# A change to a kernel

A Trainium2 kernel in Tile. Each change is traced through the code before it is run; then its result is given, and at the end why.

## The inputs

From the reference program:

~~~python
D_MODEL = 1024
BATCH = 1
SEQ = 512
DEPTH = 2
GRID_W = 64
CTX_LEN = 256
HEAD_DIM = 64
ROPE_BASE = 10000.0
NORM_EPS = 1e-6
NEG_INF = -1e30
Q_BLOCK = 128
DIFF_HEADS = 4
DIFF_WIDTH = DIFF_HEADS * 2 * HEAD_DIM
NA_HEADS = 8
NA_WIDTH = NA_HEADS * HEAD_DIM
NA_MAX_ROWS = 8
NA_COLS = 16
AB_Q_COLS = DIFF_WIDTH + NA_WIDTH
AB_IN = 3 * DIFF_WIDTH + 3 * NA_WIDTH
AB_OUT = DIFF_WIDTH + NA_WIDTH
GQA_HEADS = 16
GQA_KV_HEADS = 4
GQA_GROUP = GQA_HEADS // GQA_KV_HEADS
SWA_WINDOW = 128
C_Q_COLS = GQA_HEADS * HEAD_DIM
C_KV_COLS = GQA_KV_HEADS * HEAD_DIM
C_IN = C_Q_COLS + 2 * C_KV_COLS
FFN_HIDDEN = (8 * D_MODEL + 3 * 256 - 1) // (3 * 256) * 256
N_EVEN = (DEPTH + 1) // 2
N_ODD = DEPTH // 2
kernel_name = "hybrid_diffattn_natten_swa_prefix_trunk"
_drawn_inputs = setup_inputs
def setup_inputs(seed: int = 0) -> dict:
    key = jax.random.key(seed)
    ks = jax.random.split(key, 19)
    nrm = lambda k, shape, std: jax.random.normal(k, shape, jnp.float32) * std
    D = D_MODEL
    return {
        'x': nrm(ks[0], (BATCH, SEQ, D), 1.0),
        'c': nrm(ks[1], (BATCH, D), 1.0),
        'ctx': nrm(ks[2], (BATCH, CTX_LEN, D), 1.0),
        'c_ctx': nrm(ks[3], (D,), 1.0),
        'ada_w': nrm(ks[4], (DEPTH, D, 6 * D), 0.5 * D ** -0.5),
        'ada_b': nrm(ks[5], (DEPTH, 6 * D), 0.02),
        'norm_g': 1.0 + nrm(ks[6], (DEPTH, 2, D), 0.01),
        'w_in_ab': nrm(ks[7], (N_EVEN, D, AB_IN), D ** -0.5),
        'w_out_ab': nrm(ks[8], (N_EVEN, AB_OUT, D), AB_OUT ** -0.5),
        'diff_lambda': nrm(ks[9], (N_EVEN, 4, HEAD_DIM), 0.1),
        'diff_sub_g': 1.0 + nrm(ks[10], (N_EVEN, 2 * HEAD_DIM), 0.01),
        'na_rpb': nrm(ks[11], (N_EVEN, NA_HEADS, 2 * NA_MAX_ROWS - 1, 2 * NA_COLS - 1), 0.1),
        'w_in_c': nrm(ks[12], (N_ODD, D, C_IN), D ** -0.5),
        'w_out_c': nrm(ks[13], (N_ODD, C_Q_COLS, D), C_Q_COLS ** -0.5),
        'attn_sinks': nrm(ks[14], (N_ODD, GQA_HEADS), 0.5),
        'ffn_w1': nrm(ks[15], (DEPTH, D, FFN_HIDDEN), D ** -0.5),
        'ffn_w3': nrm(ks[16], (DEPTH, D, FFN_HIDDEN), D ** -0.5),
        'ffn_w2': nrm(ks[17], (DEPTH, FFN_HIDDEN, D), FFN_HIDDEN ** -0.5),
        'final_g': 1.0 + nrm(ks[18], (D,), 0.01),
    }
def setup_inputs(seed=0):
    import zlib
    import numpy as np
    out = dict(_drawn_inputs(seed))
    spreads = {}
    factors = {'norm_g': 8.0,
     'diff_lambda': 8.0,
     'diff_sub_g': 21.95,
     'na_rpb': 8.0,
     'attn_sinks': 8.0,
     'final_g': 32.686}
    for name, (base, spread) in spreads.items():
        noise = np.random.default_rng([zlib.crc32(name.encode()), seed]).standard_normal(out[name].shape)
        drawn = base * np.exp(spread * noise) if base else spread * noise
        out[name] = jnp.asarray(drawn.astype(out[name].dtype))
    for name, factor in factors.items():
        out[name] = (out[name] * factor).astype(out[name].dtype)
    return out
~~~

## The kernel

This version passes the check below. Parts that the changes do not touch are left out, as marked.

~~~python
from contextlib import ExitStack, nullcontext
import concourse.bass as bass
import concourse.tile as tile
from concourse import mybir
from concourse._compat import with_exitstack
from concourse.masks import make_identity
F32 = mybir.dt.float32
F32R = mybir.dt.float32r
AF = mybir.ActivationFunctionType
ALU = mybir.AluOpType
AX = mybir.AxisListType
PSUM = bass.MemoryType.PSUM
P = 128
D = 1024
KT = D // P
NX = 512
NC = 256
NT = NX + NC
ROWS = 8
COLS = 64
HID = 2816
HT = HID // P
EPS = 1e-6
# ... lines 24 to 26 left out
def f32(ap):
    return ap.bitcast(F32)
# ... lines 29 to 56 left out
):
    nc = tc.nc
    const = ctx.enter_context(tc.tile_pool(name="const", bufs=1, reuse_waits="tile"))
    wpool = ctx.enter_context(tc.tile_pool(name="wpool", bufs=3, reuse_waits="tile"))
# ... lines 61 to 64 left out
    by_hand = ExitStack()
    by_hand.enter_context(tc.manual_schedule(engines={ENG.PE, ENG.DVE, ENG.Activation, ENG.Pool, ENG.SP}))
# ... lines 67 to 72 left out
    xr = [res_tile() for _ in range(KT)]
# ... lines 74 to 78 left out
    ones = const.tile([P, P], F32, name="ones")
    nc.vector.memset(ones, 1.0)
    epst = const.tile([P, 1], F32, name="epst")
# ... lines 82 to 93 left out
    mod = [const.tile([P, 6, 2, KT], F32, name=f"mod{l}") for l in range(2)]
    amod = [const.tile([P, 2, 2, KT], F32, name=f"amod{l}") for l in range(2)]
# ... lines 96 to 100 left out
        def add(self, src, kind="w", eng=None):
# ... lines 102 to 107 left out
            raw = self.pools["raw"]().tile([P, 1024], F32, tag="raw", name="raw")
            nc.sync.dma_start(raw if len(src.shape) == 2 else raw.rearrange("p (a n) -> p a n", a=src.shape[1]), src)
            return raw
        def request(self, upto):
            while len(self.raws) < min(upto, len(self.items)):
                src, kind, _ = self.items[len(self.raws)]
                if kind == "made":
                    self.raws.append([self.load(z) for z in src])
                    continue
                pool, tag = (self.pools["ada"], "ada") if kind == "ada" and self.pools.get("ada") else (wpool, "raw")
                raw = pool.tile([P, 1024], F32, tag=tag, name="raw")
                nc.sync.dma_start(raw, src)
                self.raws.append(raw)
# ... lines 121 to 144 left out
        def next(self, ahead=2, more=0):
            self.make(self.at + 1 + ahead)
            self.request(len(self.loaded) + more if more else min(self.at + 4, len(self.loaded) + 3))
            self.at += 1
            return self.loaded[self.at - 1]
        def part_tiles(self):
            pool = self.pools["parts"]()
            return [pool.tile([P, 1024], F32R, tag=z, name=z) for z in ("wh", "wl")]
# ... lines 153 to 158 left out
    S = Stream()
    def split(hi, lo, src, scale=1.0):
        nc.scalar.activation(hi, src, AF.Copy, scale=scale)
        return nc.vector.tensor_sub(lo, src, f32(hi))
    def split_by_dma(hi, lo, src):
        nc.scalar.activation(lo, src, AF.Copy, scale=-1.0)
        nc.gpsimd.dma_start(f32(lo), src, accum_op=ALU.add)
        nc.scalar.copy(hi, src)
    def mm3(ps, wh, wl, xh, xl, n=KT):
        for k in range(n):
            nc.tensor.matmul(ps, wh(k), xh(k), start=k == 0, stop=False)
            nc.tensor.matmul(ps, wh(k), xl(k), start=False, stop=False)
            end = nc.tensor.matmul(ps, wl(k), xh(k), start=False, stop=k == n - 1)
        return end
    def keep_busy(ps, n, after=None):
        for _ in range(n):
# ... lines 175 to 179 left out
    before = [None]
    def wo_slices(t, i):
        return [(lambda k, v=z.rearrange("p (i k m) -> p i k m", i=2, m=P)[:, i]: v[:, k, :]) for z in t]
# ... lines 183 to 190 left out
    def ada_out(sb, psum, pieces):
        pt = psum()
# ... lines 193 to 215 left out
        nc.vector.scalar_tensor_tensor(junk, raw, 1.0, cs[0], op0=ALU.mult, op1=ALU.mult, accum_out=col[:, 0])
        nc.vector.scalar_tensor_tensor(junk, raw, 1.0, cs[1], op0=ALU.mult, op1=ALU.mult, accum_out=col[:, 1])
# ... lines 218 to 220 left out
    class PoolMap:
        def __init__(self, **tags):
            self.tags = tags
        def tile(self, shape, dtype, tag, name, **kw):
            pool, t, bufs = self.tags[tag]
            return pool.tile(shape, dtype, tag=t, name=name, bufs=bufs)
    def act_tables(name, after):
        with tc.issue_after(after.ins):
            return nc.scalar.preload_act_table_set(name)
# ... lines 230 to 234 left out
    def rstd_of(ps, accs, dim, pool):
        n = accs[0].shape[-1]
        for i, a in enumerate(accs):
            nc.tensor.matmul(ps[:, 0:n], ones, a, start=i == 0, stop=i == len(accs) - 1)
        return rstd_from(ps, n, dim, pool)
    def rstd_from(ps, n, dim, pool):
        v = pool.tile([P, n], F32, tag="ns_v", name="ns_v")
        y = pool.tile([P, n], F32, tag="ns_y", name="ns_y")
        t = pool.tile([P, n], F32, tag="ns_t", name="ns_t")
        nc.scalar.activation(t, ps[:, 0:n], AF.Ln, bias=epst, scale=1.0 / dim)
        nc.vector.tensor_scalar(v, ps[:, 0:n], 1.0 / dim, EPS, op0=ALU.mult, op1=ALU.add)
        nc.scalar.activation(y, t, AF.Exp, scale=-0.5)
# ... lines 247 to 250 left out
    def sq_sum(xs, pool, apart=False):
        n = xs[0].shape[-1]
        accs = [pool.tile([P, n], F32, tag=f"ns_a{e}", name="ns_a") for e in range(2)]
        for k, xk in enumerate(xs):
            e = int(k in (1, 3, 5))
            if k < 2:
                nc.scalar.activation(accs[e], xk, AF.Square)
                continue
            sq = pool.tile([P, n], F32, tag="ns_s", name="ns_s", bufs=2)
            nc.scalar.activation(sq, xk, AF.Square)
            if apart and k == KT - 1:
                return accs + [sq]
            if e:
                nc.gpsimd.tensor_add(accs[e], accs[e], sq)
            else:
                nc.vector.tensor_add(accs[e], accs[e], sq)
        return accs
    hb = [hpool.tile([P, 2, NT], F32R, name=f"hb{k}") for k in range(KT)]
    hx, hc = [t[:, :, 0:NX] for t in hb], [t[:, :, NX:NT] for t in hb]
    def h_make(k, h, xk, r, l, i, v, pool):
        n = h.shape[-1]
        t = pool.tile([P, n], F32, tag="ns_h", name="ns_h", bufs=2)
        b = mod[l][:, 3 * i, v, k : k + 1]
        nc.vector.scalar_tensor_tensor(t, xk, amod[l][:, i, v, k : k + 1], r, op0=ALU.mult, op1=ALU.mult)
        act = nc.scalar.activation(h[:, 0, :], t, AF.Identity, bias=b, scale=1.0)
        h_made.append((act, nc.vector.scalar_tensor_tensor(h[:, 1, :], t, b, f32(h[:, 0, :]), op0=ALU.add, op1=ALU.subtract)))
        return act
    xh = lambda k: hx[k][:, 0, :]
    xl = lambda k: hx[k][:, 1, :]
    ch = lambda k: hc[k][:, 0, :]
    cl = lambda k: hc[k][:, 1, :]
# ... lines 282 to 295 left out
    def rope_of(ps, pool, t=None):
        if t is None:
            t = pool.tile([P, NX], F32, tag="rt", name="rt", bufs=2)
        u = pool.tile([P, NX], F32, tag="ru", name="ru", bufs=1)
        nc.vector.stream_shuffle(u, ps, mask=SWAP16)
# ... lines 301 to 304 left out
    def unbroken(products):
        last = None
        for f in products:
            with tc.issue_after(last.ins) if last else nullcontext(), tc.high_priority() if last else nullcontext():
                last = f()
# ... lines 310 to 328 left out
    def v_group(ps, g, w):
        for j in range(2):
            tt = 2 * g + j
            for k in range(KT):
                wh, wl = w[k // 4][0](k % 4), w[k // 4][1](k % 4)
# ... lines 334 to 358 left out
    def half(t, i):
        return t[:, 512 * i : 512 * i + 512]
    def pair_weights(l, p, pool):
        state = []
        def fn(raw):
            if raw:
                (a11, a12), (a21, a22) = ([half(z, i) for i in range(2)] for z in raw)
                sums = [pool.tile([P, 1024], F32, tag="sum", name="sum") for _ in range(2)]
                (s1, s3), (s2, s4) = ([half(z, i) for i in range(2)] for z in sums)
                def ready(n):
# ... lines 369 to 385 left out
        hi, lo = S.part_tiles()
# ... lines 387 to 408 left out
    def pair_weights0(p):
        raws, done = [], []
# ... lines 411 to 424 left out
                hi, lo = [small_parts[0].tile([P, 512], F32R, tag=t, name=t) for t in ("wh", "wl")]
# ... lines 426 to 434 left out
        hi, lo = S.part_tiles()
# ... lines 436 to 439 left out
        hi, lo = t[:, 0:1024], t[:, 1024:2048]
# ... lines 441 to 444 left out
        hi, lo = S.part_tiles()
# ... lines 446 to 489 left out
    with ExitStack() as st:
        sps = st.enter_context(tc.tile_pool(name="a_s", bufs=2, space=PSUM, reuse_waits="tile"))
        lin = st.enter_context(tc.tile_pool(name="a_lin", bufs=2, space=PSUM, reuse_waits="tile"))
        tps = st.enter_context(tc.tile_pool(name="a_t", bufs=2, space=PSUM, reuse_waits="tile"))
        linp = lambda: lin.tile([P, NX], F32, tag="lin", name="lin")
        tp = lambda shape=(P, 512): tps.tile(list(shape), F32, tag="t", name="t")
# ... lines 496 to 505 left out
        sp = st.enter_context(tc.tile_pool(name="a_stack", bufs=2, reuse_waits="tile"))
        rp = st.enter_context(tc.tile_pool(name="a_rope", bufs=1, reuse_waits="tile"))
        rbuf = rp.tile([P, 2 * NX], F32, name="rbuf")
        rt = [rbuf[:, 0:NX], rbuf[:, NX : 2 * NX]]
        def qk_tiles(u):
# ... lines 511 to 514 left out
            if u < 4:
                units[u]["k2"] = sp.tile([P, 2, NT], F32R, tag="k2", name="k2", bufs=1)
        def qk_x(u, key, ps):
            col = NC + 64 if key == "q" and u >= 4 else NC
            scale = -0.125 if key == "q" else 1.0
# ... lines 520 to 523 left out
        def qk_c(u, key, w):
            wh, wl = w
# ... lines 526 to 533 left out
        with ExitStack() as s0:
            p0 = s0.enter_context(tc.tile_pool(name="p0", bufs=1, reuse_waits="tile"))
# ... lines 536 to 546 left out
                    t = z.tile([P, 1024], F32, tag="raw" if z is wpool else "ada", name="raw")
# ... lines 548 to 551 left out
                raw = wpool.tile([P, 1024], F32, tag="raw", name="raw")
# ... lines 553 to 585 left out
                sb = p0.tile([P, NX], F32, tag="ns_t", name="ada_acc")[:, 0:256]
# ... lines 587 to 602 left out
                return [pool.tile([P, 1024], F32R, tag=t, name=t) for t in ("wh", "wl")] + [raw]
# ... lines 604 to 676 left out
            t = p0.tile([P, NX], F32, tag="ns_v", name="ns_a")
            accs = [t[:, NC * e : NC * e + NC] for e in range(2)]
            def c_sq(k):
# ... lines 680 to 682 left out
                sq = p0.tile([P, NX], F32, tag="ns_s", name="ns_s", bufs=2)[:, 0:NC]
# ... lines 684 to 725 left out
            nct = lambda tag: p0.tile([P, NX], F32, tag=tag, name=tag, bufs=2 if tag == "ns_s" else 1)[:, 0:NC]
# ... lines 727 to 729 left out
            rus = [rp.tile([P, NX], F32, tag="ru", name="ru", bufs=1), p0.tile([P, NX], F32, tag="ns_s", name="ru", bufs=2)]
# ... lines 731 to 739 left out
                t = p0.tile([P, NC], F32, tag="ns_h", name="ns_h", bufs=2)
# ... lines 741 to 754 left out
            for k in range(KT):
                for ps, w in ((pck, wk), (pcq, wq)):
                    wh, wl = (z.rearrange("p (k m) -> p k m", m=P)[:, k, :] for z in w[0:2])
# ... lines 758 to 773 left out
            lamt = p0.tile([P, 2 * NC], F32, tag="ns_s", name="lamt", bufs=2)[:, 0:NC].rearrange("p (a d) -> p a d", d=64)
            nc.gpsimd.dma_start(lamt, lam4)
            lprod = p0.tile([P, NX], F32, tag="ns_v", name="lprod")[:, 0:P].rearrange("p (a d) -> p a d", d=64)
# ... lines 777 to 800 left out
            def f(g):
                if g == 0:
                    d["w"] = vload()
                    vunits[u] = sp.tile([P, 6, 256], F32, tag="v", name="v")
                ps = linp().rearrange("p (t c) -> p t c", t=2)
                v_group(ps, g, d["w"])
                nc.scalar.copy(vunits[u][:, 2 * g : 2 * g + 2, :], ps)
# ... lines 808 to 810 left out
        def softmax_ctx(u):
            s = sp2((P, 2, 2, 256))
            if u < 4:
                q, k1, k2 = (units[u][z] for z in ("q", "k", "k2"))
# ... lines 815 to 838 left out
            return ap.tile([P, *n, P], F32, tag="pt", name="pt", bufs=1)
        turned = {}
        def diff_steps(u):
            at = ap.tile([P, NT], F32, tag="at", name="at")
            vc = slice((u % 2) * P, (u % 2) * P + P)
            steps = []
            def x_step(i):
                d = {}
                def a():
                    q, k1, k2 = (units[u][z] for z in ("q", "k", "k2"))
# ... lines 849 to 864 left out
                def b():
# ... lines 866 to 868 left out
                    pt = turned["d"]
# ... lines 870 to 891 left out
            def cb():
# ... lines 893 to 897 left out
                pt = pt_tile(4).rearrange("p (a b) c -> p a (b c)", b=2)
# ... lines 899 to 903 left out
                sq = ap.tile([P, NT], F32, tag="p", name="sn_q", bufs=5)
# ... lines 905 to 927 left out
        def na_steps(u):
            at = ap.tile([P, NT], F32, tag="at", name="at")
            hv = [slice(64 * (2 * (u % 2) + c), 64 * (2 * (u % 2) + c) + 64) for c in range(2)]
            steps = []
            def x_step(j):
# ... lines 933 to 938 left out
                def a():
                    qh, kh = heads_of(u)
                    ql = [lambda a, t=t: t[:, a, NC + P * j : NC + P * (j + 1)] for t in qh]
                    bias = nbs[j % 2]
# ... lines 943 to 964 left out
                def b():
# ... lines 966 to 968 left out
                    pt = turned["n"]
# ... lines 970 to 1025 left out
            def f(s_, k):
                if (s_, k) == (2, 0):
                    load_rows([tables, rbuf])
                junk = rp.tile([P, NX], F32, tag="ru", name="junk", bufs=1).bitcast(mybir.dt.bfloat16)
                raw = S.next()
                if s_ < 5:
                    return ada_rows(0, s_, k, [tables, rbuf], raw, junk)
                with tc.issue_after(last_sum[0].ins):
                    ada_rows(0, s_, k, [tables, rbuf], raw, junk)
# ... lines 1035 to 1047 left out
            def f():
                if m < KT - 1:
                    raw = ap.tile([P, NT], F32, tag="p", name="ar", bufs=5)
                    nc.sync.dma_start(raw, aT_dram[m])
                    parts = [(0, COLS, NC)]
                else:
                    raw = att0[m]
                    parts = [(0, COLS - 8, NC + 64), (COLS - 8, COLS, NC)]
                for c0, c1, a in parts:
                    z = [hx[m][:, i, :].rearrange("p (r c) -> p r c", r=ROWS)[:, :, c0:c1] for i in range(2)]
                    src = raw[:, a : a + ROWS * (c1 - c0)].rearrange("p (c r) -> p r c", r=ROWS)
                    nc.scalar.copy(z[0], src)
                    nc.vector.tensor_sub(z[1], src, f32(z[0]))
                split(hc[m][:, 0, :], hc[m][:, 1, :], raw[:, 0:NC])
            return f
        def wo_chunk(m, w, which, k0):
            wh, wl = wo_slices(w, m % 2)
# ... lines 1065 to 1080 left out
            def f():
                w = S.next()
                for m in (2 * t, 2 * t + 1):
                    wo_chunk(m, w, "x", 0)
                    wo_chunk(m, w, "c", 0)
# ... lines 1086 to 1114 left out
        held = []
# ... lines 1116 to 1124 left out
        nmap = PoolMap(
            ns_a0=(ap, "at", 2), ns_a1=(ap, "at", 2), ns_s=(ap, "p", 5), ns_h=(ap, "p", 5),
            ns_v=(ap, "at", 2), ns_y=(ap, "at", 2), ns_t=(ap, "p", 5),
# ... lines 1128 to 1134 left out
        nmap = PoolMap(
            ns_a0=(sp, "k1", 2), ns_a1=(sp, "k1", 2), ns_s=(sp, "v", 2), ns_h=(sp, "q", 2),
            ns_v=(sp, "k1", 2), ns_y=(sp, "k2", 1), ns_t=(sp, "v", 2),
# ... lines 1138 to 1142 left out
    with ExitStack() as st:
        H = NT // 2
        fp = st.enter_context(tc.tile_pool(name="f_work", bufs=1, reuse_waits="tile"))
        small_parts.append(st.enter_context(tc.tile_pool(name="f_parts", bufs=1, reuse_waits="tile")))
# ... lines 1147 to 1163 left out
        class Carve:
            def __init__(self, places):
                sq = [2, 3]
                self.places = places
                self.tags = dict(ns_a0=[0], ns_a1=[1], ns_s=sq, ns_h=sq, ns_v=[4], ns_y=[5], ns_t=[0])
            def tile(self, shape, dtype, tag, name, **kw):
                turn = self.tags[tag]
                turn.append(turn.pop(0))
                return self.places[turn[-1]]
# ... lines 1173 to 1247 left out
        def seven(c, u, first=lambda: None, late=False):
            def product(name, part):
                ps = fps()[:, 0:H]
                wh, wl = (wslice(z) for z in part)
# ... lines 1252 to 1292 left out
        def down(js, count):
            n = 1024 // len(js)
            for it in range(len(js)):
                hi, lo = S.next(S.fitting(3, 3), 1)
                for m0 in range(it * n // P, (it + 1) * n // P, 2):
                    ps = [(fps(), fps()[:, 0:NC]) for _ in range(2)]
                    for a, j in enumerate(js):
                        for i in range(2):
                            w = slice(n * a + (m0 + i) * P - n * it, n * a + (m0 + i + 1) * P - n * it)
# ... lines 1302 to 1307 left out
        def down_last(js):
            w = [S.next(3 - i, 1) for i in range(4)]
            part = lambda i, m: [z[:, m * P : (m + 1) * P] for z in w[i]]
            ps = [fps() for _ in range(KT)]
            for i in range(2):
                for m in range(KT):
                    mm_down(ps[m], *part(i, m), js[i], 0, i == 0, False)
            for m in range(KT):
                for i in (2, 3):
                    mm_down(ps[m], *part(i, m), js[i], 0, False, i == 3)
                to_residual(m, ps[m], 0)
            for m in range(KT):
                ps = fps()[:, 0:NC]
                for i in range(4):
                    mm_down(ps, *part(i, m), js[i], 1, i == 0, i == 3)
# ... lines 1323 to 1326 left out
            sums = [spool0[0][:, NC * i : NC * i + NC] for i in range(2)]
            c_sums.extend(sq_sum(cr, Carve(sums + [q[:, NC * i : NC * i + NC] for i in range(2)])))
        rows(4, h_made[-1][1])
        for n, sg in enumerate(supers0):
            for p in sg:
# ... lines 1332 to 1340 left out
                else:
# ... lines 1342 to 1350 left out
                    z, u = z_tile(), s_tile()
                    mul = lambda i, y: nc.vector.tensor_mul(c[i], y, c[i])
                    end = seven([z[:, 0], z[:, 1], u, z[:, 0]], u, lambda: mul(0, z[:, 0]))
                    mul(3, z[:, 0])
                    mul(1, z[:, 1])
                    mul(2, u)
                    g_made[:] = [nc.scalar.copy(g[:, 0, :], q), nc.vector.tensor_sub(g[:, 1, :], q, f32(g[:, 0, :]))]
                    end = g_made[1]
                    gt[2 * p], gt[2 * p + 1] = g[:, :, 0:NT], g[:, :, NT : 2 * NT]
                    rows(1 if p < 9 else 0, end)
# ... lines 1361 to 1366 stand in the diff
        tps = st.enter_context(tc.tile_pool(name="g_t", bufs=3, space=PSUM, reuse_waits="tile"))
        npool = st.enter_context(tc.tile_pool(name="g_norm", bufs=1, reuse_waits="tile"))
        kp = st.enter_context(tc.tile_pool(name="g_kv", bufs=1, reuse_waits="tile"))
        gp = st.enter_context(tc.tile_pool(name="g_work", bufs=2, reuse_waits="tile"))
        linp = lambda: lin.tile([P, NX], F32, tag="lin", name="lin")
        tp = lambda shape=(P, 512): tps.tile(list(shape), F32, tag="t", name="t")
        XC = NC + 2
        gm = kp.tile([P, 2, 642], F32, name="gm")
        gm0 = kp.tile([P, 2, 514], F32, name="gm0")
        k1 = kp.tile([P, 2, 2, NT + 2], F32R, name="gk1")
        k2 = kp.tile([P, 2, 2, NT + 2], F32R, name="gk2")
# ... lines 1378 to 1387 left out
        def q_tile(m):
            qs[m] = gp.tile([P, 2, NX], F32R, tag="gq", name="gq", bufs=4)
            return qs[m]
        def k_x(i, w):
            ps = tp()
            mm3(ps, *w, xh, xl)
            evac_whole(k1[:, i], XC, NX, rope_of(ps, gp), 1.0)
        def k_c(i, w):
            ps = tp()
            mm3(ps[:, 0:NC], *w, ch, cl)
            evac_whole(k1[:, i], 2, NC, ps[:, 0:NC], 1.0)
            swap_halves(k2[:, i], k1[:, i])
        def v_part(g, w):
            ps = tp((P, 2, 256))
            v_group(ps, g, w)
            nc.scalar.copy(v[:, 2 * g : 2 * g + 2, :], ps)
        cmap = PoolMap(ns_v=(gp, "p", 5), ns_y=(gp, "p", 5), ns_t=(gp, "p", 5), ns_h=(gp, "p", 5))
        qs = {}
        w0 = [wslice(t) for t in S.next()]
        k_x(0, w0)
        r = rstd_of(linp(), c_sums, D, cmap)
        for k in range(KT):
            h_make(k, hc[k], cr[k], r, 1, 0, 1, cmap)
        wv = [tuple(wslice(t, 256) for t in S.next(1 - i)) for i in range(2)]
# ... lines 1412 to 1414 left out
        ps = tp()
        mm3(ps, *[wslice(t) for t in S.next()], xh, xl)
        evac_whole(q_tile(0), 0, NX, rope_of(ps, gp), -0.125)
        w1_ = [wslice(t) for t in S.next()]
# ... lines 1419 to 1422 left out
        def att(m):
            if m < 4:
                return hc[2 * m], hc[2 * m + 1]
            return [hx[m][:, i, :].rearrange("p (a n) -> p a n", a=2) for i in range(2)]
# ... lines 1427 to 1430 left out
        jobs, filler, turned = [], [], [None]
        now = [0]
        s_of, p_of, rs_of, mx_of = {}, {}, {}, {}
        x1 = {}
# ... lines 1435 to 1440 left out
        def score_products(n):
# ... lines 1442 to 1444 left out
            keys = (k2, k1) if j else (k1, k2)
            s_of[n] = [sps.tile([P, 1024], F32, tag="s", name="s") for _ in range(2)]
            for o, k in ((512 - XC, slice(0, XC)), (512, slice(XC + lo * P, XC + hi * P + P))):
                for z, (a, b) in enumerate(((0, 0), (0, 1), (1, 0))):
                    for c in range(2):
                        r = slice(64 * c, 64 * c + 64)
                        nc.tensor.matmul(
                            s_of[n][c][:, o : o + k.stop - k.start], qs[m][r, a, i * P : (i + 1) * P],
                            keys[c][r, side, b, k], start=z == 0, stop=z == 2,
                        )
        def masked(n):
            m, i = divmod(n, 4)
            rs_of[n], mx_of[n] = (gp.tile([P, 2], F32, tag=z, name=z, bufs=4) for z in ("rs", "mx"))
            for c in range(2):
                sv = s_of[n][c][:, 512 - XC : 512 - XC + width(n)]
                nc.vector.tensor_tensor_reduce(
                    out=sv, in0=sv, in1=(gm0 if i == 0 else gm)[:, c, 0 : width(n)], op0=ALU.add, op1=ALU.min,
                    scale=1.0, scalar=snk[:, 2 * m + c : 2 * m + c + 1], accum_out=mx_of[n][:, c : c + 1],
                )
        def powers(n, c):
            p = gp.tile([P, 642], F32, tag="p", name="p", bufs=5)
            nc.scalar.activation(
                p[:, 0 : width(n)], s_of[n][c][:, 512 - XC : 512 - XC + width(n)], AF.Exp,
                bias=mx_of[n][:, c : c + 1], scale=-1.0, accum_out=rs_of[n][:, c : c + 1],
            )
            p_of[n, c] = p
        def divided(n):
            nc.vector.reciprocal(rs_of[n], rs_of[n])
            for c in range(2):
                z = p_of[n, c][:, 2 : width(n)]
                nc.gpsimd.tensor_scalar(z, z, rs_of[n][:, c : c + 1], 1.0, op0=ALU.mult, op1=ALU.mult)
        def turn_products(n):
            if n % 2 == 0:
                turned[0] = gp.tile([P, 2, 10, P], F32, tag="pt", name="pt", bufs=1)
            ts = [tp((P, 4, P)) for _ in range(2)]
# ... lines 1480 to 1482 left out
            if width(n) > XC + 2 * P:
                ts.append(tp((P, 4, P)))
# ... lines 1485 to 1487 left out
        def turn_copy(n, ts, c, copy):
            pt, h = turned[0], n % 2
            if c == 2:
                if len(ts) == 3:
                    copy(pt[:, :, 5 * h + 4, :], ts[2][:, 0:2, :])
            elif n % 4 == 0:
                copy(
                    pt[:, c, 0:6, :].rearrange("p (a b) n -> p a b n", b=3)[:, :, 0:2, :],
                    ts[c].rearrange("p (a b) n -> p a b n", b=2),
                )
            else:
                copy(pt[:, c, 5 * h : 5 * h + 4, :], ts[c])
        def value_products(n):
            m, i = divmod(n, 4)
            i, kv, pt, o, both = i + 1, m // 2, turned[0], tp(), slice(0, 2 * P)
            def term(k, z, cols):
                return (lambda c: v[:, k, 64 * kv : 64 * kv + 64], lambda c: pt[:, c, z, :], cols)
            values(o, [
                term(0, slice(0, 6, 5), both),
                *([term(i, 2, slice(0, P))] if i > 1 else []),
                term(1 + i, slice(3, 8, 4), both),
                term(2 + i, slice(4, 9, 4), both),
                *([term(3 + i, 9, slice(P, 2 * P))] if i < 3 else []),
# ... lines 1511 to 1525 stand in the diff
            t = gp.tile([P, NX], F32, tag="rt", name="rt", bufs=2)
            nc.scalar.copy(t, ps)
            def rope():
                u = gp.tile([P, NX], F32, tag="ru", name="ru", bufs=1)
                nc.vector.stream_shuffle(u, t, mask=SWAP16)
                nc.vector.tensor_mul(t, t, cost)
                nc.gpsimd.tensor_mul(u, u, sint)
                nc.gpsimd.tensor_add(t, t, u)
                q = q_tile(m)
                jobs.append((
                    1, now[0] + 2, 0.75, lambda: nc.scalar.activation(q[:, 0, :], t, AF.Copy, scale=-0.125),
                    lambda: nc.vector.scalar_tensor_tensor(q[:, 1, :], t, -0.125, f32(q[:, 0, :]), op0=ALU.mult, op1=ALU.subtract),
                ))
            jobs.append((0, now[0] + 1, 1.43, lambda: None, rope))
            to_make()
        def q_products(m):
            d = {}
            def f(z):
                k, part = divmod(z, 3)
                if z == 0:
                    d["w"], d["ps"] = [wslice(t) for t in S.next(0)], linp()
                wh, wl = d["w"]
                nc.tensor.matmul(d["ps"], (wl if part == 2 else wh)(k), (xl if part == 1 else xh)(k), start=z == 0, stop=z == 23)
                if z == 23:
                    q_end(m, d["ps"])
            return [lambda z=z: f(z) for z in range(24)]
        def residual(m, cs, ps):
# ... lines 1553 to 1604 stand in the diff
                    jobs.remove(job)
                    picked.append(job)
                    job[3]()
            if 0 < n <= last:
                divided(n - 1)
            if n < last:
                score_products(n)
                masked(n)
            if not odd and 4 <= n <= last:
                dst, o = value_products(n - 4)
# ... lines 1615 to 1622 stand in the diff
            if n < last:
                powers(n, 0)
            if not odd and 4 <= n <= last:
                nc.scalar.copy(dst[0], o)
                nc.vector.tensor_sub(dst[1], o, f32(dst[0]))
            if n < last:
                powers(n, 1)
            if ts:
                if odd:
                    turn_copy(n - 2, ts, 1, scalar_copy if n < last else vector_copy)
                else:
                    turn_copy(n - 2, ts, 0, scalar_copy)
                    turn_copy(n - 2, ts, 1, vector_copy)
                turn_copy(n - 2, ts, 2, scalar_copy)
# ... lines 1637 to 1692 stand in the diff
        fp = st.enter_context(tc.tile_pool(name="h_work", bufs=1, reuse_waits="tile"))
        npool = PoolMap(
            ns_a0=(fp, "s", 2), ns_a1=(fp, "s", 2), ns_s=(fp, "q", 2), ns_h=(fp, "q", 2),
            ns_v=(fp, "s", 2), ns_y=(fp, "s", 2), ns_t=(fp, "s4", 1),
        )
        wmore = st.enter_context(tc.tile_pool(name="h_parts", bufs=3, reuse_waits="tile"))
        rmore = st.enter_context(tc.tile_pool(name="h_raw", bufs=1, reuse_waits="tile"))
        spool.append(st.enter_context(tc.tile_pool(name="h_sums", bufs=2, reuse_waits="tile")))
        S.pools["parts"] = Turns(wmore, wmore, wmore, wpool, wpool, wpool)
        S.pools["raw"] = Turns(rmore, wpool, wpool, wpool)
# ... lines 1703 to 1706 left out
        sums = {}
        def token_sums():
            full = []
            for k in range(0, KT // 2, 2):
                t = f32(g_tile()).rearrange("p a (b n) -> p a b n", b=2)
                for b in range(2):
                    for i in range(2):
                        h = hx[k + b + 4 * i]
                        nc.vector.tensor_add(t[:, b, i, :], f32(h[:, 0, :]), f32(h[:, 1, :]))
                    full.append(t[:, b])
            for k, t in enumerate(full):
                b11, b12, b21, b22 = (t[:, i, c] for i in range(2) for c in halves)
                z = spool[0].tile([P, 1024], F32, tag="sum", name="sum")
                z = [half(z, i) for i in range(2)]
                t1, t2, t3, t4 = (z[i][:, c] for i in range(2) for c in halves)
                nc.vector.tensor_sub(t1, b11, b12)
                nc.vector.scalar_tensor_tensor(t2, t1, -1.0, b22, op0=ALU.mult, op1=ALU.subtract)
# ... lines 1724 to 1726 left out
                for i, (na, nb) in enumerate((("t1", "t2"), ("t3", "t4"))):
                    if i:
                        both = fp.tile([P, 2, 2, H], F32R, tag=f"ts{k}", name="ts")
                        split(both[:, :, 0, :], both[:, :, 1, :], z[i].rearrange("p (a n) -> p a n", a=2))
                        sums[na, k], sums[nb, k] = both[:, 0], both[:, 1]
                    else:
                        for q, nm in enumerate((na, nb)):
                            sums[nm, k] = hc[4 * q + k]
                            split(sums[nm, k][:, 0, :], sums[nm, k][:, 1, :], z[i][:, halves[q]])
                sums["b11", k] = hx[k][:, :, halves[0]]
                sums["b21", k] = hx[k + 4][:, :, halves[0]]
                sums["b22", k] = hx[k + 4][:, :, halves[1]]
        gt = {}
        def plain_pair(p):
            g = g_tile()
            for j in (2 * p, 2 * p + 1):
                ps = [fps() for _ in range(2)]
                if j:
                    w = []
                    for i in range(2):
                        w.append([wslice(z) for z in S.next()])
# ... lines 1748 to 1759 stand in the diff
                gt[j] = g[:, :, NX * (j % 2) : NX * (j % 2) + NX]
                split(gt[j][:, 0, :], gt[j][:, 1, :], s)
        def seven():
            def product(name, part, ps=None):
                ps = fps()[:, 0:H] if ps is None else ps
                wh, wl = (wslice(z) for z in part)
                for k in range(4):
                    b = sums[name, k]
                    nc.tensor.matmul(ps, wh(k), b[:, 0, :], start=k == 0, stop=False)
                    nc.tensor.matmul(ps, wh(k), b[:, 1, :], start=False, stop=False)
                    nc.tensor.matmul(ps, wl(k), b[:, 0, :], start=False, stop=k == 3)
                return ps
            def two(*names, ps=(None, None)):
                t = S.next(4, 3)
                return [product(nm, [half(z, i) for z in t], ps[i]) for i, nm in enumerate(names)]
# ... lines 1775 to 1778 left out
            nc.scalar.copy(s, p1)
# ... lines 1780 to 1782 left out
            g2, _ = two("t2", "b22", ps=(None, r3))
            nc.vector.tensor_add(c[0], g2, s)
            nc.vector.tensor_add(c[1], g1, c[0])
            nc.vector.scalar_tensor_tensor(
                q[:, 2 * H : 4 * H].rearrange("p (a n) -> p a n", a=2), g3.unsqueeze(1).to_broadcast([P, 2, H]), -1.0,
                q[:, 0 : 2 * H].rearrange("p (a n) -> p a n", a=2), op0=ALU.mult, op1=ALU.subtract,
# ... lines 1789 to 1804 left out
        def to_residual(m, ps, c):
            return nc.vector.scalar_tensor_tensor(x1[m][:, c], ps, mod[1][:, 5, 0, m : m + 1], x1[m][:, c], op0=ALU.mult, op1=ALU.add)
        def down(js):
            for i in range(2):
                ps = [fps() for _ in range(4)]
                for n, j in enumerate(js):
                    if n % 2 == 0:
                        hi, lo = S.next(4, 3)
                    for m in range(4):
                        c = slice(512 * (n % 2) + P * m, 512 * (n % 2) + P * m + P)
# ... lines 1815 to 1818 left out
                for m in range(4):
                    to_residual(4 * i + m, ps[m], slice(0, NX))
        fo, gains = [], []
        def norm_tiles(i):
            a = (spool[0], "sum", 2) if i else (fp, "s", 2)
            return PoolMap(ns_a0=a, ns_a1=a, ns_s=(fp, "q", 2), ns_v=(fp, "s", 2), ns_y=a, ns_t=(fp, "s4", 1))
        def final_norm(i):
            c = halves[i]
            pool = norm_tiles(i)
            sq = sq_sum([x1[k][:, c] for k in range(KT)], pool, apart=i == 1)
# ... lines 1829 to 1866 left out
def _layout(i):
# ... lines 1868 to 1903 left out
    key = [np.concatenate([np.arange(128), np.arange(384, 512)])] + [np.arange(128 * j, 256 + 128 * j) for j in range(3)]
    nb = np.full((4, 4, P, 2, 256), NEG, f)
    for j in range(4):
        cq, rq = tok[j] // ROWS, tok[j] % ROWS
        ck, rk = key[j] // ROWS, key[j] % ROWS
        cs = np.clip(cq - 8, 0, COLS - 16)
# ... lines 1910 to 1956 left out
~~~

## The check

Each version is built for the chip and then run in the instruction-level simulator with its race detector on. The run must end, and the outputs must be finite and agree with the reference within bounds. A version can fail by a data race, a semaphore race, a deadlock, NaN or inf, wrong values, a read of memory that it has not written, or a refusal by the build. The simulator fills memory that was never written with NaN and refuses most reads of bytes that still belong to an earlier tile. Tile gives a tile its slot at its first write; tiles of one tag take their slots in the order in which the code first writes them, while other ready work may be reordered; a deadlock over slots is found when the kernel is built.

## Change 1, to the kernel above

~~~diff
--- before.py
+++ after.py
@@ -1361,6 +1361,7 @@
         while ada_raw:
             rows(1, end)
         down_last(hidden(supers0[-1]))
+    by_hand = ExitStack()
     with ExitStack() as st:
         sps = st.enter_context(tc.tile_pool(name="g_s", bufs=2, space=PSUM, reuse_waits="tile"))
         lin = st.enter_context(tc.tile_pool(name="g_lin", bufs=1, space=PSUM, reuse_waits="tile"))
@@ -1511,15 +1512,15 @@
                 term(1, slice(1, 7, 5), both),
             ])
             return [z[:, i // 2, :] for z in att(m)], o[:, both]
-        def to_make():
+        def to_make(place=None, ready=0):
             n = len(S.loaded)
             S.request(n + 3)
             raw = S.raws[n][:, :]
-            hi, lo = (wpool.tile([P, 1024], F32R, tag=z, name=z) for z in ("wh", "wl"))
+            hi, lo = place or (wpool.tile([P, 1024], F32R, tag=z, name=z) for z in ("wh", "wl"))
             S.loaded.append((hi, lo))
             for i in range(2):
                 jobs.append((
-                    2, now[0] + 1, 0.8, lambda i=i: nc.scalar.copy(half(hi, i), half(raw, i)),
+                    2, max(now[0] + 1, ready), 0.8, lambda i=i: nc.scalar.copy(half(hi, i), half(raw, i)),
                     lambda i=i: nc.vector.tensor_sub(half(lo, i), half(raw, i), f32(half(hi, i))),
                 ))
         def q_end(m, ps):
@@ -1553,52 +1554,70 @@
             gate = mod[1][:, 2, 0, m : m + 1]
             nc.vector.scalar_tensor_tensor(x1[m][:, cs], ps, gate, x1[m][:, cs], op0=ALU.mult, op1=ALU.add)
         wos = {}
-        def wo_products(m, second, cs, ps=None):
+        def wo_products(m):
             d = {}
             def f(z):
                 k, part = divmod(z, 3)
-                key = second, m // 2
                 if z == 0:
-                    if key not in wos:
-                        wos[key] = S.next(0)
-                    x1.setdefault(m, xr[m])
-                    d["ps"] = ps() if ps else linp()
-                wh, wl = wo_slices(wos[key], m % 2)
-                if second:
-                    rhs, o = hx[4 + k][:, int(part == 1), cs], d["ps"][:, 0 : cs.stop - cs.start]
-                else:
-                    rhs, o = att(k)[int(part == 1)], d["ps"].rearrange("p (a n) -> p a n", a=2)
-                nc.tensor.matmul(o, (wl if part == 2 else wh)(k), rhs, start=z == 0, stop=z == 11)
+                    if m % 2 == 0:
+                        wos[m // 2] = S.next(0)
+                    x1[m], d["ps"] = xr[m], linp()
+                wh, wl = wo_slices(wos[m // 2], m % 2)
+                o = d["ps"].rearrange("p (a n) -> p a n", a=2)
+                nc.tensor.matmul(o, (wl if part == 2 else wh)(k), att(k)[int(part == 1)], start=z == 0, stop=z == 11)
                 if z == 11:
-                    residual(m, cs, d["ps"][:, 0 : cs.stop - cs.start])
-                    if not second and m % 2:
+                    residual(m, slice(0, NX), d["ps"])
+                    if m == 5:
+                        to_make()
+                        to_make([gp.tile([P, 2, NX], F32R, tag="gq", name="gq", bufs=4).rearrange("p a n -> p (a n)") for _ in range(2)])
+                    elif m == 7:
+                        keys = k2.rearrange("p a b n -> p (a b n)")
+                        to_make([keys[:, 0:1024], keys[:, 1024:2048]], last)
+                        to_make()
+                    elif m % 2:
                         to_make()
             return [lambda z=z: f(z) for z in range(12)]
+        halves = [slice(0, 256), slice(256, 512)]
+        whole, partial = slice(0, NX), {}
+        def second_products(m, ks, cs, o):
+            if m // 2 + 4 not in wos:
+                wos[4 + m // 2] = S.next(0)
+            wh, wl = wo_slices(wos[4 + m // 2], m % 2)
+            for k in ks:
+                for part in range(3):
+                    nc.tensor.matmul(
+                        o, (wl if part == 2 else wh)(k), hx[4 + k][:, int(part == 1), cs],
+                        start=k == partial.get(m, 0) and part == 0, stop=k == (2 if cs == whole else 3) and part == 2,
+                    )
+        def early(m, k, d={}):
+            if k == 0:
+                d[m] = sps.tile([P, NX], F32, tag="s", name="s") if m % 2 else linp()
+            second_products(m, [k], whole, d[m])
+            if k == 2:
+                residual(m, whole, d[m])
+                partial[m] = 3
         def fill(n):
             for _ in range(n):
                 filler.pop(0)()
         for m in range(1, 8):
             filler += q_products(m)
-        whole = slice(0, NX)
         for m in range(8):
-            filler += wo_products(m, 0, whole)
-        o0 = wo_products(0, 1, whole)
-        filler += o0[:9]
+            filler += wo_products(m)
+        filler += [lambda m=m, k=k: early(m, k) for m in range(5) for k in range(3)]
         counts = [
             (0, 24), (0, 14), (0, 10), (0, 11), (0, 2), (0, 11), (0, 5), (0, 14), (0, 5),
             (0, 11), (0, 2), (0, 11), (0, 5), (0, 14), (0, 5), (0, 11), (0, 2), (0, 11),
             (0, 4), (8, 5), (0, 4), (3, 10), (0, 2), (0, 12), (0, 4), (8, 5), (0, 4), (3, 10), (0, 2), (0, 12),
-            (0, 4), (0, 5), (0, 0), (0, 0),
+            (0, 1), (0, 2), (0, 4), (0, 4),
         ]
         scalar_copy, vector_copy = nc.scalar.copy, nc.vector.tensor_copy
         last = 4 * 8
-        by_hand = ExitStack()
         by_hand.enter_context(tc.manual_schedule(engines={ENG.PE, ENG.DVE, ENG.Activation, ENG.Pool}))
         to_make()
         for n in range(last + 2):
             now[0] = n
             odd = n % 2
-            room, picked = 2.6 if odd else 0.9, []
+            room, picked = 9 if n > last - 2 else 2.6 if odd else 0.9, []
             for job in sorted(jobs, key=lambda z: z[:2]):
                 if job[1] <= n and job[2] <= room:
                     room -= job[2]
@@ -1615,8 +1634,6 @@
             ts = None
             if n >= 2:
                 fill(counts[n][0])
-                if n == last + 1:
-                    pass
                 ts = turn_products(n - 2)
                 if odd:
                     turn_copy(n - 2, ts, 0, scalar_copy)
@@ -1637,56 +1654,112 @@
             fill(counts[n][1])
             for job in picked:
                 job[4]()
-            if n == last:
-                big = [sps.tile([P, 1024], F32, tag="s", name="s") for _ in range(2)]
-                place = [lambda z=z: half(big[z // 2], z % 2) for z in range(4)]
-                outs = [o0] + [wo_products(m, 1, whole if m < 2 else slice(0, 256), place[m - 1]) for m in range(1, 5)]
-                for f in outs[1][:9]:
-                    f()
             if n % 4 == 0 and 0 < n + 4 < last:
                 sink(n // 4 + 1, gm0)
             if n % 4 == 0 and 0 < n < last:
                 sink(n // 4, gm)
-        for m in (2, 3):
-            for f in outs[m][:9]:
-                f()
         dst, o = value_products(last - 2)
         nc.scalar.copy(dst[0], o)
         nc.vector.tensor_sub(dst[1], o, f32(dst[0]))
-        for f in outs[4][:9]:
-            f()
+        fill(4)
+        assert not jobs and not filler
+        turned = gp.tile([P, 2, 10, P], F32, tag="pt", name="pt", bufs=1).rearrange("p a b n -> p (a b n)")
+        sq = [turned[:, 256 * i : 256 * i + 256] for i in range(KT)]
+        room = [gp.tile([P, NX], F32, tag="rt", name="rt", bufs=2) for _ in range(2)] + [gp.tile([P, NX], F32, tag="ru", name="ru", bufs=1)]
+        room = [z[:, c] for z in room for c in halves]
+        scaled = [gp.tile([P, 642], F32, tag="p", name="p", bufs=5) for _ in range(4)]
+        scaled = [z[:, c] for z in scaled for c in halves]
+        h_of = [hc, [z[:, :, halves[1]] for z in hx]]
+        def square(m, c):
+            nc.scalar.activation(sq[m], x1[m][:, halves[c]], AF.Square)
+            if m in (1, 3):
+                nc.gpsimd.tensor_add(sq[m], sq[m - 1], sq[m])
+        def paired():
+            nc.vector.tensor_add(sq[5], sq[4], sq[5])
+        def sum_products(ps, ms):
+            for m in ms:
+                nc.tensor.matmul(ps, ones, sq[m], start=m == 1, stop=m == 7)
+        def root(ps, c):
+            v_, y, t = room[3 * c : 3 * c + 3]
+            nc.scalar.activation(t, ps, AF.Ln, bias=epst, scale=1.0 / D)
+            nc.vector.tensor_scalar(v_, ps, 1.0 / D, EPS, op0=ALU.mult, op1=ALU.add)
+            nc.scalar.activation(y, t, AF.Exp, scale=-0.5)
+            nc.scalar.activation(t, y, AF.Square)
+            nc.vector.scalar_tensor_tensor(t, t, -0.5, v_, op0=ALU.mult, op1=ALU.mult)
+            nc.vector.scalar_tensor_tensor(y, t, 1.5, y, op0=ALU.add, op1=ALU.mult)
+            return y
+        def h_hi(k, c, r):
+            nc.vector.scalar_tensor_tensor(scaled[k], x1[k][:, halves[c]], amod[1][:, 1, 0, k : k + 1], r, op0=ALU.mult, op1=ALU.mult)
+            nc.scalar.activation(h_of[c][k][:, 0, :], scaled[k], AF.Identity, bias=mod[1][:, 3, 0, k : k + 1], scale=1.0)
+        def h_lo(k, c):
+            h = h_of[c][k]
+            nc.vector.scalar_tensor_tensor(
+                h[:, 1, :], scaled[k], mod[1][:, 3, 0, k : k + 1], f32(h[:, 0, :]), op0=ALU.add, op1=ALU.subtract,
+            )
+        places = [linp] + [lambda: sps.tile([P, NX], F32, tag="s", name="s")] * 2 + [tp] * 3
+        place = lambda: (places.append(places.pop(0)), places[-1]()[:, 0:256])[1]
+        outs = {}
+        def rest(m, c):
+            outs[m, c] = place()
+            second_products(m, range(partial.get(m, 0), 4), halves[c], outs[m, c])
+        def summed(m, c):
+            residual(m, halves[c], outs[m, c])
+            square(m, c)
+        def more_weights(by_dma):
+            S.request(len(S.loaded) + 3)
+            raw = S.raws[len(S.loaded)]
+            hi, lo = (wpool.tile([P, 1024], F32R, tag=z, name=z) for z in ("wh", "wl"))
+            S.loaded.append((hi, lo))
+            if by_dma:
+                return split_by_dma(hi, lo, raw)
+            nc.scalar.copy(hi, raw)
+            return lambda: nc.vector.tensor_sub(lo, raw, f32(hi))
+        for m in range(KT):
+            rest(m, 0)
+            summed(m, 0)
+            if m == 5:
+                paired()
+        ps = place()
+        sum_products(ps, (1, 3, 5, 6, 7))
         for m in range(5):
-            for f in outs[m][9:]:
-                f()
-        by_hand.close()
-        assert not jobs and not filler
-        def wo1(m, w, c0, n):
-            wh, wl = wo_slices(w, m % 2)
-            ps = tp()
-            cs = slice(c0, c0 + n)
-            mm3(ps[:, 0:n], wh, wl, lambda k: hx[4 + k][:, 0, cs], lambda k: hx[4 + k][:, 1, cs], 4)
-            residual(m, cs, ps[:, 0:n])
-        wos[1, 3] = S.next(0)
-        for m in (5, 6, 7):
-            wo1(m, wos[1, m // 2], 0, 256)
-        held = [(m, wos[1, m // 2]) for m in range(2, KT)]
-        halves = [slice(0, 256), slice(256, 512)]
-        sums = sq_sum([x1[k][:, halves[0]] for k in range(KT)], npool)
-        for m, w in held[:1]:
-            wo1(m, w, 256, 256)
-        r = rstd_of(tp(), sums, D, cmap)
+            rest(m, 1)
+            summed(m, 1)
+        more_weights(True)
+        r = root(ps, 0)
+        for m in range(5, KT):
+            rest(m, 1)
+        h_hi(0, 0, r)
+        h_hi(1, 0, r)
+        h_lo(0, 0)
+        h_hi(2, 0, r)
+        h_lo(1, 0)
+        summed(5, 1)
+        paired()
+        h_hi(3, 0, r)
+        h_lo(2, 0)
+        summed(6, 1)
+        h_hi(4, 0, r)
+        h_lo(3, 0)
+        summed(7, 1)
+        ps = place()
+        sum_products(ps, (1, 3, 5, 6, 7))
+        h_hi(5, 0, r)
+        h_lo(4, 0)
+        h_hi(6, 0, r)
+        h_lo(5, 0)
+        h_hi(7, 0, r)
+        h_lo(6, 0)
+        lo = more_weights(False)
+        h_lo(7, 0)
+        r2 = root(ps, 1)
+        h_hi(0, 1, r2)
+        h_hi(1, 1, r2)
         for k in range(KT):
-            h_make(k, hc[k], x1[k][:, halves[0]], r, 1, 1, 0, cmap)
-        for m, w in held[1:]:
-            wo1(m, w, 256, 256)
-        nmap = PoolMap(
-            ns_a0=(npool, "ns_a0", 1), ns_a1=(npool, "ns_a1", 1), ns_s=(npool, "ns_s", 2), ns_h=(gp, "gq", 4),
-            ns_v=(gp, "p", 5), ns_y=(gp, "p", 5), ns_t=(gp, "p", 5),
-        )
-        r = rstd_of(tp(), sq_sum([x1[k][:, halves[1]] for k in range(KT)], nmap), D, nmap)
-        for k in range(KT):
-            act = h_make(k, hx[k][:, :, halves[1]], x1[k][:, halves[1]], r, 1, 1, 0, nmap)
-        act_tables("silu_and_others", act)
+            h_lo(k, 1)
+            if k + 2 < KT:
+                h_hi(k + 2, 1, r2)
+        lo()
+        nc.scalar.preload_act_table_set("silu_and_others")
         for k in range(KT):
             nc.sync.dma_start(f32(hx[k][:, :, halves[0]]), f32(hc[k]))
     with ExitStack() as st:
@@ -1748,12 +1821,14 @@
                         mm3(ps[i], *w[i], xh, xl)
                 else:
                     w = [[wslice(z) for z in S.next(1 - i)] for i in range(2)]
-                    for c in range(2):
-                        for i in range(2):
-                            if c:
-                                mm3(ps[i][:, halves[1]], *w[i], lambda k: hx[k][:, 0, halves[1]], lambda k: hx[k][:, 1, halves[1]])
-                            else:
-                                mm3(ps[i][:, halves[0]], *w[i], ch, cl)
+                    for c, h in ((0, hc), (1, [z[:, :, halves[1]] for z in hx])):
+                        for k in range(KT):
+                            for i, (wh, wl) in enumerate(w):
+                                o = ps[i][:, halves[c]]
+                                nc.tensor.matmul(o, wh(k), h[k][:, 0, :], start=k == 0, stop=False)
+                                nc.tensor.matmul(o, wh(k), h[k][:, 1, :], start=False, stop=False)
+                                nc.tensor.matmul(o, wl(k), h[k][:, 0, :], start=False, stop=k == KT - 1)
+                    by_hand.close()
                 s = fp.tile([P, NX], F32, tag="s4", name="silu", bufs=1)
                 nc.scalar.activation(s, ps[0], AF.Silu)
                 nc.vector.tensor_mul(s, ps[1], s)
~~~

### Trace

1. The diff in order.
   - An empty `by_hand` before the attention scope.
   - `to_make` gains `place` and `ready`.
   - `wo_products` loses its second half. At m=5 and m=7 it makes extra weights, in two `gq` tiles and in `k2`.
   - `second_products` and `early` accumulate in `lin` and `s` banks, with `partial` marking what is done.
   - The filler list, the last four `counts` and `room` change.
   - The old tail goes. New squares live in a `pt` tile, roots in `rt`/`ru`, scaled x in `p`, with `place()` cycling lin, s, s, t, t, t and `more_weights` using wpool.
   - `plain_pair` j=0 interleaves the two projections and closes `by_hand`.

2. Does the filler run dry exactly? Steps 0 to 17 sum to 96+72=168=7*24. Steps 18 to 29 sum to 4+13+4+13+2+12+4+13+4+13+2+12=96=8*12. The last four give 1+2+4+4=11, and `fill(4)` makes 15=5*3. The list has 9+9+12+4=34 entries, one per n in 0..33. It closes.

3. Are the jobs all picked?
   - m=5 ends at fill 168+72=240. The sum after n=26 is 237 and `counts[27][0]` is 3, so now=27 and four jobs of 0.8 are ready at 28. Room 0.9 at n=28 takes one; room 2.6 at n=29 takes three.
   - m=7 ends at 264, in n=29. The first ffn item has two jobs ready at 30, taken at 30 and 31. The keys item has two ready at 32, both taken under room 9.
   - `assert not jobs` holds for these.

4. Which weights sit where? Call the eight output chunks W0..W7 and the next items F0, F1, F2. The pushes are W3 at m=1, W4 at m=3, W5 and W6 at m=5, W7 and F0 at m=7, then F1 and F2. `wos[4 + m // 2]` draws W4 for m=0,1, W5 for 2,3, W6 for 4,5 and W7 for 6,7, in stream order. In wpool's three slots W5 follows W2 (read through m=5), F0 follows W3 (read through m=7), F1 follows W4 and F2 follows W5. All readers of W4 and W5 are written before `more_weights(True)`. No slot waits on a later use.

5. Are the borrowed buffers free?
   - Two `gq` tiles follow q0..q7 in four slots, so they take those of q4 and q5, last read by `score_products(23)`; the writes come at n=28 and 29. Each is 2*512=1024 columns of F32R, matching a weight.
   - `k2` flattens to 2*2*770=3080 columns, and 2048 are used. Its last score read is n=31, and the copies are written at n=32 after it. Both are F32R views written by ScalarE and VectorE, whole before their matmuls.

6. Can raw slots form a cycle? The second `to_make` at m=5 requests raw F0, which needs raw W5's slot, whose reads are written only at n=28 and 29. The DMA waits on SP while ScalarE goes on. Nothing before those reads needs F0, first read at n=30. At m=7 raw F2 waits for raw F0, last read at n=31, and F2 is first read in `more_weights(False)`. No cycle appears.

7. Do the split sums start and stop correctly? In `early`, `partial.get(m, 0)` is 0, so start falls at k=0 part 0, and stop at k=2 because `cs == whole`. Then `partial[m]` is 3, and `rest` runs k=3 with start and stop inside it. For m=5..7, k runs 0..3. Each group owns its tile, so no other start clears its bits, which matters by the Trainium skill's PSUM page, where a start clears a whole bank's bits. Every one of the 12 terms is added once.

8. Are the head outputs ready? k=0..2 reads hx[4..6]. Head 6 is completed by `value_products(26)` at step 30, and its copies precede `fill(1)` of that step. Head 7 ends after the loop, and k=3 runs only in `rest`. The data are there.

9. PSUM slots. Early m=1 and m=3 take `s` tiles at n=32 and 33, after the exps of n=31; early 0, 2, 4 take `lin`, each after the earlier residual. In the tail, `s` serves (1,0), (2,0), (7,0), the sum, (4,1), (5,1). The last waits for the reader of (4,1), and `summed(4, 1)` is written before `rest(5, 1)`. `t` serves 3, 4, 5 of half 0, then 0, 1, 2, 6, 7 of half 1, then the second sum, which follows (2,1), already summed. `lin` serves 0 and 6 of half 0, then (3,1). No wait points forward.

10. Norm arithmetic. sq1 holds 0+1, sq3 holds 2+3, `paired` makes sq5 hold 4+5, and 6 and 7 stand alone; matmuls over 1, 3, 5, 6, 7 cover eight. Half 1 overwrites after the half-0 sum reads are written, so the WAR is tracked. `root` computes exp(-0.5 ln v), then y*(1.5-0.5*v*y*y). Room slices for c=0 are rt1a, rt1b, rt2a and for c=1 rt2b, rua, rub, disjoint, so r survives through `h_hi(7, 0)`.

11. `scaled[k]` for half 1 is rewritten after every `h_lo(k, 0)`. Half 0 goes to hc, whose attention data were last read by `wo_products`; half 1 goes to hx columns 256:512 after the second sum, hence after all products. The hc to hx DMAs follow in tracked order. Pool touches only SBUF. `split_by_dma` is accumulate from GpSimd, which the Trainium skill's DMA page allows on SWDGE only; Tile supplies the waits around it.

12. `plain_pair` j=0: two tiles, group c=0 of each closes at k=7 before c=1 starts in the same bank. The start clears bits, not data, so the first half stays. F0 and F1 are the two drawn, and F2 starts j=1.

13. What stays unseen: where the first `by_hand` is closed, and whether item F4, requested by the second `more_weights`, is of kind "made", which would draw from `self.pools["raw"]()` before its reset. These lines are left out, and no fault follows from the printed ones.

14. Forecast: no certain fault is found. The riskiest new access is W7 written over `k2`; `ready=last` puts it after the score reads of n=31, and tracking orders it. The remaining risk lies in build-time slot order and the early stream requests. A pass is expected.

Verdict before the run: it passes the check (chance of passing: 75 in 100).

### Result

The version passed the check.

## Why change 1 passed

A near version deadlocked:

~~~text
DeadlockException: Deadlock detected!
Tile raw_12081 (needed by I-12082, InstDMACopy from kernel.py::119) is waiting for a slot of tag 'raw' (without tag= or offset=, a tile's tag is its name) of pool 'wpool' (bufs=3); all of that tag's slots are held by raw_11668, raw_11670, raw_11997.
Tile s_11964 (needed by I-11965, InstMatmult from kernel.py::1681) is waiting for a slot of tag 's' (without tag= or offset=, a tile's tag is its name) of pool 'g_s' (bufs=2); all of that tag's slots are held by s_11818, s_11851.
If the tiles on a line above must be live at the same time, raise bufs= for their tag or give some of them another tag.
[cut]
~~~

From that version to this one (the hunks that bear on the fault; 2 others are left out):

~~~diff
--- before.py
+++ after.py
@@ -1579,22 +1579,22 @@
             return [lambda z=z: f(z) for z in range(12)]
         halves = [slice(0, 256), slice(256, 512)]
-        second = {}
-        def second_product(m, k, cs=slice(0, NX)):
-            if m % 2 == 0 and m // 2 + 4 not in wos:
+        whole, partial = slice(0, NX), {}
+        def second_products(m, ks, cs, o):
+            if m // 2 + 4 not in wos:
                 wos[4 + m // 2] = S.next(0)
             wh, wl = wo_slices(wos[4 + m // 2], m % 2)
-            for part in range(3):
-                nc.tensor.matmul(
-                    second[m][:, cs], (wl if part == 2 else wh)(k), hx[4 + k][:, int(part == 1), cs],
-                    start=k == part == 0, stop=k == 3 and part == 2 and (m > 4 or cs.start > 0),
-                )
-        def early(m, k):
+            for k in ks:
+                for part in range(3):
+                    nc.tensor.matmul(
+                        o, (wl if part == 2 else wh)(k), hx[4 + k][:, int(part == 1), cs],
+                        start=k == partial.get(m, 0) and part == 0, stop=k == (2 if cs == whole else 3) and part == 2,
+                    )
+        def early(m, k, d={}):
             if k == 0:
-                if m in (1, 3):
-                    z = sps.tile([P, 1024], F32, tag="s", name="s")
-                    second[m], second[m + 1] = half(z, 0), half(z, 1)
-                elif m == 0:
-                    second[m] = linp()
-            second_product(m, k)
+                d[m] = sps.tile([P, NX], F32, tag="s", name="s") if m % 2 else linp()
+            second_products(m, [k], whole, d[m])
+            if k == 2:
+                residual(m, whole, d[m])
+                partial[m] = 3
         def fill(n):
             for _ in range(n):
@@ -1697,7 +1697,13 @@
                 h[:, 1, :], scaled[k], mod[1][:, 3, 0, k : k + 1], f32(h[:, 0, :]), op0=ALU.add, op1=ALU.subtract,
             )
-        def second_sum(m):
-            residual(m, halves[1], second[m][:, halves[1]])
-            square(m, 1)
+        places = [linp] + [lambda: sps.tile([P, NX], F32, tag="s", name="s")] * 2 + [tp] * 3
+        place = lambda: (places.append(places.pop(0)), places[-1]()[:, 0:256])[1]
+        outs = {}
+        def rest(m, c):
+            outs[m, c] = place()
+            second_products(m, range(partial.get(m, 0), 4), halves[c], outs[m, c])
+        def summed(m, c):
+            residual(m, halves[c], outs[m, c])
+            square(m, c)
         def more_weights(by_dma):
             S.request(len(S.loaded) + 3)
@@ -1709,27 +1715,18 @@
             nc.scalar.copy(hi, raw)
             return lambda: nc.vector.tensor_sub(lo, raw, f32(hi))
-        for m in range(5):
-            second_product(m, 3, halves[0])
-        for m in range(5, KT):
-            second[m] = tp()
-            for k in range(4):
-                second_product(m, k, halves[0])
         for m in range(KT):
-            residual(m, halves[0], second[m][:, halves[0]])
-            square(m, 0)
+            rest(m, 0)
+            summed(m, 0)
             if m == 5:
                 paired()
-        ps = sps.tile([P, 1024], F32, tag="s", name="s")
-        ps = [half(ps, c)[:, 0:256] for c in range(2)]
-        sum_products(ps[0], (1, 3, 5, 6, 7))
+        ps = place()
+        sum_products(ps, (1, 3, 5, 6, 7))
         for m in range(5):
-            second_product(m, 3, halves[1])
-        for m in range(5):
-            second_sum(m)
+            rest(m, 1)
+            summed(m, 1)
         more_weights(True)
-        r = root(ps[0], 0)
+        r = root(ps, 0)
         for m in range(5, KT):
-            for k in range(4):
-                second_product(m, k, halves[1])
+            rest(m, 1)
         h_hi(0, 0, r)
         h_hi(1, 0, r)
~~~

The easiest place to break is the first norm sum, written on an `s` tag with two slots while PE order is fixed by `manual_schedule`.

In the near version, `early` put products 1 and 2 in one `s` tile and 3 and 4 in another. Their second halves were finished only by `second_product(m, 3, halves[1])` and read by `second_sum(m)`. Both stood after `sum_products(ps[0], ...)`, whose tile was a third `s`. That first write needs a slot whose release depends on later PE matmuls. The message fits: `s_11964`, needed by matmul I-11965, waits while `s_11818` and `s_11851` hold both slots. The `raw_12081` line is likely a consequence, since the weight reads behind the stalled matmul never happen.

Here `early` runs `residual(m, whole, d[m])` at k=2, so the partial sum over k=0 to 2 (nine matmuls) goes to `x1` and the bank is released. `partial[m] = 3` makes `rest` add only k=3 in a new tile. In `s` the order is (1,0), (2,0), (7,0), the sum, (4,1), (5,1). (1,0) and (2,0) have been summed before their slots return, and `root(ps, 0)`, which reads the sum, is written before `rest(5, 1)`. The rule is that a slot returns only after all of its tile's accesses.

On a chip. No chip run of this version is shown, and a pass in the simulator leaves that open.

The trace in hindsight. The forecast was right. Step 9 decided it, by walking the `lin`, `s` and `t` slots; step 7 covered the split sums that make it possible. One detail of step 5 is false: the two `gq` tiles are written only at n=29. The four jobs ready at 28 are sorted stably, so the one taken at n=28 is the first half of W5, which goes to wpool, and both halves of W6 follow at n=29. The conclusion of the step stands, since the last read of q5 is at n=23. The conclusions of the other steps hold against the printed lines. Recounted: 168 + 96 + 11 + 4 = 279 fillers, against 7*24 + 8*12 + 5*3 = 279.

Steps 4 and 6 rest partly on left-out lines: how many weights were loaded before the loop, and what kind the later stream items are. Step 13 names two such doubts. The pass settles that neither breaks this build or simulation; it does not show where the first `by_hand` closes or what kind F4 is.

To carry over. When partial sums are parked in PSUM under a manual schedule, list each tag's tiles by first write, and check that the last access of the tile giving up the slot does not stand behind the new tile's first write in an engine's fixed order.
